# Low-order key term of the split-precision attention logits (memory and sparse heads), with its key build and its matmuls cut to half the partitions

A Trainium2 kernel in Tile, reviewed for correctness before it was run.

## The reference

~~~python
import jax, jax.numpy as jnp
from jax import lax
import numpy as np
D_MODEL = 1024
BATCH = 1
SEQ = 1024
DEPTH = 1
HG_HEADS = 4
HG_DK = 128
HG_DV = 128
HG_WIDTH = HG_HEADS * HG_DV
SA_HEADS = 4
SA_DH = 64
SA_WIDTH = SA_HEADS * SA_DH
MEM_HEADS = 4
MEM_DH = 64
MEM_WIDTH = MEM_HEADS * MEM_DH
MIX_WIDTH = HG_WIDTH + SA_WIDTH + MEM_WIDTH
IDX_HEADS = 8
IDX_DH = 64
TOPK_MAX = 256
N_MEM = 256
D_FF = -(-8 * D_MODEL // (3 * 256)) * 256
CHUNK = 64
Q_BLOCK = 128
EPS = 1e-6
IN_SIZES = (HG_HEADS * HG_DK, HG_HEADS * HG_DK, HG_WIDTH, HG_WIDTH,
            SA_WIDTH, SA_WIDTH, SA_WIDTH,
            IDX_HEADS * IDX_DH, IDX_DH, IDX_HEADS,
            MEM_WIDTH)
IN_WIDTH = sum(IN_SIZES)
kernel_name = "hgrn2_dsa_memory_hybrid_block"
f32 = jnp.float32
def rmsnorm(x, gain):
    x32 = x.astype(f32)
    y = x32 * lax.rsqrt(jnp.mean(x32 * x32, axis=-1, keepdims=True) + EPS)
    return (y * gain.astype(f32)).astype(x.dtype)
def split_in(p):
    offs, acc = [], 0
    for s in IN_SIZES[:-1]:
        acc += s
        offs.append(acc)
    return jnp.split(p, offs, axis=-1)
def to_chunks(a, B, N):
    return a.reshape(B, N, CHUNK, a.shape[2], a.shape[3]).transpose(1, 0, 3, 2, 4)
def hgrn2_mix(q, f_logit, i, g, lb, out_gain):
    B, L = q.shape[:2]
    N = L // CHUNK
    lb = lb.reshape(HG_HEADS, HG_DK)
    z = f_logit.astype(f32)
    log_f = jnp.logaddexp(jnp.log(lb), jnp.log1p(-lb) + jax.nn.log_sigmoid(z))
    k = (1.0 - lb) * jax.nn.sigmoid(-z)
    qf = jax.nn.silu(q.astype(f32))
    xs = (to_chunks(qf, B, N), to_chunks(k, B, N),
          to_chunks(i.astype(f32), B, N), to_chunks(log_f, B, N))
    causal = jnp.tril(jnp.ones((CHUNK, CHUNK), dtype=bool))
    def step(S, inp):
        qc, kc, vc, gc = inp
        b = jnp.cumsum(gc, axis=2)
        o_inter = jnp.einsum('bhck,bhkv->bhcv', qc * jnp.exp(b), S)
        diff = b[:, :, :, None, :] - b[:, :, None, :, :]
        decay = jnp.exp(jnp.where(causal[:, :, None], diff, -jnp.inf))
        A = jnp.einsum('bhtk,bhtsk,bhsk->bhts', qc, decay, kc)
        o = o_inter + jnp.einsum('bhts,bhsv->bhtv', A, vc)
        b_last = b[:, :, -1:, :]
        S = jnp.exp(b_last[:, :, 0, :])[..., None] * S + \
            jnp.einsum('bhck,bhcv->bhkv', kc * jnp.exp(b_last - b), vc)
        return S, o
    S0 = jnp.zeros((B, HG_HEADS, HG_DK, HG_DV), f32)
    _, o = lax.scan(step, S0, xs)
    o = o.transpose(1, 0, 3, 2, 4).reshape(B, L, HG_HEADS, HG_DV)
    o = rmsnorm(o, out_gain) * jax.nn.silu(g.astype(f32))
    return o.reshape(B, L, HG_WIDTH).astype(q.dtype)
def dsa_mix(q, k, v, iq, ik, iw, q_gain, k_gain):
    B, L = q.shape[:2]
    topk = min(TOPK_MAX, L // 4)
    nb = L // Q_BLOCK
    q = rmsnorm(q, q_gain).astype(f32)
    k = rmsnorm(k, k_gain).astype(f32)
    v32 = v.astype(f32)
    ik32 = ik.astype(f32)
    iw32 = iw.astype(f32) * (IDX_HEADS ** -0.5 * IDX_DH ** -0.5)
    key_pos = jnp.arange(L)
    bidx = jnp.arange(B)[:, None, None]
    def blockify(a):
        return a.reshape(B, nb, Q_BLOCK, *a.shape[2:]).swapaxes(0, 1)
    def one_block(args):
        blk, qb, iqb, iwb = args
        qpos = blk * Q_BLOCK + jnp.arange(Q_BLOCK)
        s = jnp.einsum('bqhd,bsd->bqhs', iqb.astype(f32), ik32)
        score = jnp.einsum('bqh,bqhs->bqs', iwb, jax.nn.relu(s))
        visible = key_pos[None, :] <= qpos[:, None]
        score = jnp.where(visible[None], score, -jnp.inf)
        _, idx = lax.top_k(score, topk)
        valid = idx <= qpos[None, :, None]
        kg = k[bidx, idx]
        vg = v32[bidx, idx]
        logits = jnp.einsum('bqhd,bqkhd->bhqk', qb, kg) * (SA_DH ** -0.5)
        logits = jnp.where(valid[:, None], logits, -jnp.inf)
        p = jax.nn.softmax(logits, axis=-1)
        return jnp.einsum('bhqk,bqkhd->bqhd', p, vg)
    out = lax.map(one_block, (jnp.arange(nb), blockify(q), blockify(iq), blockify(iw32)))
    return out.swapaxes(0, 1).reshape(B, L, SA_WIDTH).astype(v.dtype)
def mem_mix(qm, mem_n, w_kv, q_gain, k_gain):
    B, L = qm.shape[:2]
    km, vm = jnp.split(mem_n @ w_kv, 2, axis=-1)
    M = mem_n.shape[1]
    km = km.reshape(B, M, MEM_HEADS, MEM_DH)
    vm = vm.reshape(B, M, MEM_HEADS, MEM_DH)
    qm = rmsnorm(qm, q_gain).astype(f32)
    km = rmsnorm(km, k_gain).astype(f32)
    logits = jnp.einsum('bqhd,bmhd->bhqm', qm, km) * (MEM_DH ** -0.5)
    p = jax.nn.softmax(logits, axis=-1)
    out = jnp.einsum('bhqm,bmhd->bqhd', p, vm.astype(f32))
    return out.reshape(B, L, MEM_WIDTH).astype(mem_n.dtype)
def setup_inputs(seed: int = 0) -> dict:
    key = jax.random.key(seed)
    ks = jax.random.split(key, 16)
    nrm = jax.random.normal
    def gain(k, n):
        return 1.0 + 0.02 * nrm(k, (DEPTH, n), f32)
    return {
        "x": nrm(ks[0], (BATCH, SEQ, D_MODEL), f32),
        "mem": nrm(ks[1], (BATCH, N_MEM, D_MODEL), f32),
        "w_in": nrm(ks[2], (DEPTH, D_MODEL, IN_WIDTH), f32) * D_MODEL ** -0.5,
        "w_out": nrm(ks[3], (DEPTH, MIX_WIDTH, D_MODEL), f32) * MIX_WIDTH ** -0.5,
        "w_mem_kv": nrm(ks[4], (DEPTH, D_MODEL, 2 * MEM_WIDTH), f32) * D_MODEL ** -0.5,
        "lb_logits": nrm(ks[5], (DEPTH, HG_HEADS * HG_DK), f32),
        "norm_mix": gain(ks[6], D_MODEL),
        "norm_mem": gain(ks[7], D_MODEL),
        "norm_ffn": gain(ks[8], D_MODEL),
        "hg_out_gain": gain(ks[9], HG_DV),
        "sa_q_gain": gain(ks[10], SA_DH),
        "sa_k_gain": gain(ks[11], SA_DH),
        "mem_q_gain": gain(ks[12], MEM_DH),
        "mem_k_gain": gain(ks[13], MEM_DH),
        "w_ffn_in": nrm(ks[14], (DEPTH, D_MODEL, 2 * D_FF), f32) * D_MODEL ** -0.5,
        "w_ffn_out": nrm(ks[15], (DEPTH, D_FF, D_MODEL), f32) * D_FF ** -0.5,
    }
def reference(x, mem, w_in, w_out, w_mem_kv, lb_logits, norm_mix, norm_mem, norm_ffn,
              hg_out_gain, sa_q_gain, sa_k_gain, mem_q_gain, mem_k_gain,
              w_ffn_in, w_ffn_out):
    B, L, _ = x.shape
    lb = jnp.cumsum(jax.nn.softmax(lb_logits.astype(f32), axis=0), axis=0)
    lb = lb - lb[0:1]
    for layer in range(DEPTH):
        h = rmsnorm(x, norm_mix[layer])
        hq, hf, hi, hg, sq, sk, sv, iq, ik, iw, mq = split_in(h @ w_in[layer])
        o_hg = hgrn2_mix(hq.reshape(B, L, HG_HEADS, HG_DK), hf.reshape(B, L, HG_HEADS, HG_DK),
                         hi.reshape(B, L, HG_HEADS, HG_DV), hg.reshape(B, L, HG_HEADS, HG_DV),
                         lb[layer], hg_out_gain[layer])
        o_sa = dsa_mix(sq.reshape(B, L, SA_HEADS, SA_DH), sk.reshape(B, L, SA_HEADS, SA_DH),
                       sv.reshape(B, L, SA_HEADS, SA_DH), iq.reshape(B, L, IDX_HEADS, IDX_DH),
                       ik, iw, sa_q_gain[layer], sa_k_gain[layer])
        mem_n = rmsnorm(mem, norm_mem[layer])
        o_mem = mem_mix(mq.reshape(B, L, MEM_HEADS, MEM_DH), mem_n, w_mem_kv[layer],
                        mem_q_gain[layer], mem_k_gain[layer])
        mixed = jnp.concatenate([o_hg, o_sa, o_mem], axis=-1)
        x = x + (mixed @ w_out[layer]).astype(x.dtype)
        h = rmsnorm(x, norm_ffn[layer])
        a, b = jnp.split(h @ w_ffn_in[layer], 2, axis=-1)
        x = x + ((jax.nn.silu(a) * b) @ w_ffn_out[layer]).astype(x.dtype)
    return x
_drawn_inputs = setup_inputs
def setup_inputs(seed=0):
    import zlib
    import numpy as np
    out = dict(_drawn_inputs(seed))
    spreads = {}
    factors = {'norm_mix': 3.855,
     'norm_mem': 8.0,
     'norm_ffn': 12.241,
     'hg_out_gain': 5.856,
     'sa_q_gain': 8.0,
     'sa_k_gain': 8.0,
     'mem_q_gain': 8.0,
     'mem_k_gain': 8.0}
    for name, (base, spread) in spreads.items():
        noise = np.random.default_rng([zlib.crc32(name.encode()), seed]).standard_normal(out[name].shape)
        drawn = base * np.exp(spread * noise) if base else spread * noise
        out[name] = __import__('jax').numpy.asarray(drawn.astype(out[name].dtype))
    for name, factor in factors.items():
        out[name] = (out[name] * factor).astype(out[name].dtype)
    return out
~~~

## The kernel before

This version passed the check below.

Parts that the change does not touch are left out, as marked.

~~~python
from contextlib import ExitStack
import numpy as np
import concourse.bass as bass
import concourse.tile as tile
from concourse import mybir
from concourse._compat import with_exitstack
F32 = mybir.dt.float32
F32R = mybir.dt.float32r
BF16 = mybir.dt.bfloat16
I32 = mybir.dt.int32
U8 = mybir.dt.uint8
I8 = mybir.dt.int8
AF = mybir.ActivationFunctionType
ALU = mybir.AluOpType
AX = mybir.AxisListType
D = 1024
L = 1024
NMEM = 256
DFF = 2816
EPS = 1e-6
NEG = -1.0e30
TOPK = 256
GROUPS = (1,) * 22
IW_SCALE = 8 ** -0.5 * 64 ** -0.5
OFF_HQ, OFF_HF, OFF_HI, OFF_HG = 0, 512, 1024, 1536
OFF_SQ, OFF_SK, OFF_SV = 2048, 2304, 2560
OFF_IQ, OFF_IK, OFF_IW, OFF_MQ = 2816, 3328, 3392, 3400
C_ID, C_ONE, C_BLK2, C_TRI, C_END = 0, 128, 129, 131, 387
HELD = 832
V_MIX, V_MEM, V_FFN, V_HGO, V_SAQ, V_SAK, V_MQ, V_MK, V_LB, V_END = (
    0, 8, 16, 24, 25, 26, 27, 28, 29, 33)
@with_exitstack
def hybrid_block(ctx, tc, xT, memT, wch, wikw, wv, wkm, wvm, woa, wob, wfi, wfo,
                 vec, cst, lvl, out):
    nc = tc.nc
    V, S, G, T = nc.vector, nc.scalar, nc.gpsimd, nc.tensor
    cp = ctx.enter_context(tc.tile_pool(name="cp", bufs=1))
    hp = ctx.enter_context(tc.tile_pool(name="hp", bufs=1))
    mp = ctx.enter_context(tc.tile_pool(name="mp", bufs=1))
    xp = ctx.enter_context(tc.tile_pool(name="xp", bufs=1))
    wp = ctx.enter_context(tc.tile_pool(name="wp", bufs=4))
    tp = ctx.enter_context(tc.tile_pool(name="tp", bufs=4))
    np_ = ctx.enter_context(tc.tile_pool(name="np", bufs=2))
    pp = ctx.enter_context(tc.tile_pool(name="pp", bufs=2, space=bass.MemoryType.PSUM))
# ... lines 45 to 49 left out
    def tmp(n=512):
        return tp.tile([128, n], F32, tag="tmp", name=nm("tmp"))
    def bank(tag):
        return pp.tile([128, 512], F32, tag=tag, name=nm(tag))
    def xt(i, shape, dt=F32):
        return xp.tile(shape, dt, tag=f"x{i}", name=nm(f"x{i}_"))
    def mt(i, shape=(128, 1024)):
        return mp.tile(list(shape), F32, tag=f"m{i}", name=nm(f"m{i}_"))
    def ht(p, k, hf):
        return hp.tile([128, 512], F32R, tag=f"h{p}{k}{hf}", name=nm("h"))
    def hs(hf):
        return slice(hf * 512, hf * 512 + 512)
    def bs(b):
        return slice(b * 128, b * 128 + 128)
    packs = cp.tile([128, HELD], F32, name="packs")
    used = [0]
# ... lines 66 to 78 left out
    QUARTERS = [slice(o, o + 32) for o in range(0, 128, 32)]
# ... lines 80 to 86 left out
    def split(hi, lo, src, eng=None):
        S.activation(hi, src, AF.Copy)
        (eng or V).tensor_sub(lo, src, hi.bitcast(F32))
    def load_page(src, nk, m, dst=None):
        n = nk * m
        st = wp.tile([128, 1024], F32, tag="wst", name=nm("wst"), bufs=2)
# ... lines 93 to 95 left out
        for c0, c1 in ((0, k0 * m), (k0 * m, n)):
            hi = wp.tile([128, 512], F32R, tag="whi", name=nm("whi"))
            lo = wp.tile([128, 512], F32R, tag="wlo", name=nm("wlo"))
            split(hi[:, :c1 - c0], lo[:, :c1 - c0], st[:, c0:c1], lo_engine[0])
            parts.append((hi, lo))
        def w(p, k):
# ... lines 102 to 104 left out
    PASSES = ((0, 0), (0, 1), (1, 0))
    def narrow_rstd(dst, ss, n, w):
        abx = np_.tile([128, 3, 32], F32, tag="abx", name=nm("abx"))
# ... lines 108 to 116 left out
    def scaled_rstd(ss, n, heads, r, r2):
        w = ss.shape[1]
        rk = np_.tile([128, 8], F32, tag="rk", name=nm("rk"))[:, :w]
# ... lines 120 to 133 left out
    def gained(hi, lo, src, g):
        S.activation(hi, src, AF.Copy, scale=g)
        V.scalar_tensor_tensor(lo, src, g, hi.bitcast(F32), op0=ALU.mult, op1=ALU.subtract)
    def proj(w, M, h, evac, nk=8, by_k=False):
# ... lines 138 to 146 left out
    def load_full(src, pages):
        st = wp.tile([128, 1024], F32, tag="wst", name=nm("wst"), bufs=2)
# ... lines 149 to 159 left out
    H = [[[None, None] for _ in range(8)] for _ in range(2)]
    rn = held(8)
    rn2 = held(8)
    rrow = cp.tile([128, 1024], F32, name="rrow")
# ... lines 164 to 180 left out
    def rms_rows(acc, hf):
        ss = bank("sm")
        for j in range(4):
            T.matmul(ss[:, j:j + 1], acc[:, bs(j)], one, start=True, stop=True)
        h4 = slice(4 * hf, 4 * hf + 4)
        narrow_rstd(rn[:, h4], ss[:, :4], D, 4)
        r = bank("sm")
        token_rows(r, rn[:, h4], 1)
        S.activation(rrow[:, hs(hf)], r, AF.Copy)
    ph[0] = "idx"
    def stack(st, ps, hf, rs, gain=None):
        o = slice(64 - rs.start, 128 - rs.start)
        if gain is None:
            S.activation(st[rs, hf], ps[rs], AF.Copy)
            V.tensor_sub(st[o, hf], ps[rs], st[rs, hf].bitcast(F32))
        else:
            g = vs[rs, gain:gain + 1]
            S.activation(st[rs, hf], ps[rs], AF.Copy, scale=g)
            V.scalar_tensor_tensor(st[o, hf], ps[rs], g, st[rs, hf].bitcast(F32),
                                   op0=ALU.mult, op1=ALU.subtract)
    ROWS = (slice(0, 64), slice(64, 128))
    ik = [xt(4 + p, [128, 1024], F32R) for p in range(2)]
    iww = held(8, 8)
    def evac_ik(ps, hf):
        t = tmp()
        V.tensor_mul(t[0:64], ps[0:64], rrow[0:64, hs(hf)])
        for o in ROWS:
            S.activation(ik[0][o, hs(hf)], t[0:64], AF.Copy)
            V.tensor_sub(ik[1][o, hs(hf)], t[0:64], ik[0][0:64, hs(hf)].bitcast(F32))
        wt = tmp()
        S.activation(wt[64:72, :], ps[64:72, :], AF.Copy, scale=IW_SCALE)
        pw = bank("sm")
        for j in range(4):
            T.matmul(pw[:, 8 * j:8 * j + 8], wt[64:72, bs(j)], ident[64:72, 64:72],
                     start=True, stop=True)
        V.tensor_mul(iww[:, 4 * hf:4 * hf + 4, :],
                     pw[:, :32].rearrange("p (a b) -> p a b", a=4),
                     rn2[:, 4 * hf:4 * hf + 4].unsqueeze(2).to_broadcast([128, 4, 8]))
    iqs = [[xt(2 * t + j, [128, 2, 512], F32R) for j in range(2)] for t in range(2)]
    def evac_iq(t):
        def evac(ps, hf):
            for j in range(2):
                stack(iqs[t][j], ps, hf, ROWS[j])
        return evac
    proj(w_iq, 128, H, evac_iq(0), by_k=True)
    ph[0] = "xn"
    for hf in range(2):
        acc = rrow[:, hs(hf)]
        for k in range(8):
            squares(xs[k][:, hs(hf)], k, hf, acc)
        rms_rows(acc, hf)
        h4 = slice(4 * hf, 4 * hf + 4)
        V.tensor_mul(rn2[:, h4], rn[:, h4], rn[:, h4])
    ph[0] = "idx"
    proj(page(1), 128, H, evac_iq(1))
    proj(w_ik, 72, H, evac_ik)
    ph[0] = "mkv"
    lvf = xt(12, [128, 5, 128])
    nc.sync.dma_start(lvf, lvl)
    for o in QUARTERS:
        G.tensor_copy(lv[o], lvf[o, :, o])
        G.tensor_copy(id32[o], ident[o, o])
    mT = [xt(6 + i, [128, 4, 256]) for i in range(2)]
    for i in range(2):
        nc.sync.dma_start(mT[i], memT[:, 4 * i:4 * i + 4, :])
    ss = bank("sm")
    mn = [[xt(8 + 2 * p + i, [128, 4, 256], F32R) for i in range(2)] for p in range(2)]
    acc = tmp(256)
    for k in range(8):
        src = mT[k // 4][:, k % 4, :]
        gained(mn[0][k // 4][:, k % 4, :], mn[1][k // 4][:, k % 4, :], src,
               vs[:, V_MEM + k:V_MEM + k + 1])
        squares(src, k, 0, acc)
    for j in range(2):
        T.matmul(ss[:, j:j + 1], acc[:, bs(j)], one, start=True, stop=True)
    rm = held(2)
    rm2 = held(2)
    narrow_rstd(rm, ss[:, :2], D, 2)
    V.tensor_mul(rm2, rm, rm)
    kms = [xt(6 + m, [128, 2, 2, 256], F32R) for m in range(2)]
    vm = xt(12, [128, 2, 256])
    for m in range(2):
        w = load_page(wkm[m], 8, 128)
        ps = bank("mm")[:, :256]
        i = 0
        for pw, p in PASSES:
            for k in range(8):
                T.matmul(ps, w(pw, k), mn[p][k // 4][:, k % 4, :], start=i == 0, stop=i == 23)
                i += 1
        kr = tmp(256)
        S.activation(kr, ps, AF.Copy)
        sq = tmp(256)
        S.activation(sq, ps, AF.Square)
        ss = bank("sm")
        for j in range(2):
            T.matmul(ss[:, 2 * j:2 * j + 2], sq[:, bs(j)], blk2, start=True, stop=True)
        rk = scaled_rstd(ss[:, :4], 64, 2, rm, rm2)
        r = bank("sm")[:, :256]
        token_rows(r, rk, 2)
        V.scalar_tensor_tensor(kr, kr, vs[:, V_MK:V_MK + 1], r, op0=ALU.mult, op1=ALU.mult)
        for j in range(2):
            rs = slice(64 * j, 64 * j + 64)
            for o in (rs, slice(64 - 64 * j, 128 - 64 * j)):
                S.activation(kms[m][o, j, 0, :], kr[rs], AF.Copy)
                V.tensor_sub(kms[m][o, j, 1, :], kr[rs], kms[m][rs, j, 0, :].bitcast(F32))
    acc = [bank("lg"), bank("lg")]
    for g in range(2):
        w = load_page(wvm[g], 4, 256)
        for tt in range(2):
            i = 0
            for pw, p in PASSES:
                for k in range(4):
                    T.matmul(acc[tt][:, :256], mn[p][g][:, k, bs(tt)], w(pw, k),
                             start=g == 0 and i == 0, stop=g == 1 and i == 11)
                    i += 1
    for tt in range(2):
        S.activation(vm[:, tt, :], acc[tt][:, :256], AF.Copy, scale=rm[:, tt:tt + 1])
    ph[0] = "idx"
    scp = {b: xt(i, [128, 1024]) for b, i in ((7, 13), (6, 14), (5, 15), (4, 16), (3, 17))}
    sc = {b: scp[b][:, :128 * (b + 1)] for b in scp}
    sc[2] = scp[4][:, 640:]
    waste = {V: scp[5][:, 768:].bitcast(I8), S: scp[3][:, 512:768].bitcast(I8),
             G: scp[3][:, 768:].bitcast(I8)}
    for t2 in range(4):
        if t2 >= 2:
            iqs[t2 % 2] = [xt(2 * (t2 % 2) + j, [128, 2, 512], F32R) for j in range(2)]
            proj(page(t2), 128, H, evac_iq(t2 % 2))
        for b in range(2, 8):
            for j in range(2):
                h = 2 * t2 + j
                for c0 in range(0, 128 * (b + 1), 512):
                    c1 = min(128 * (b + 1), c0 + 512)
                    lg = bank(("lg", "rc")[j])
                    for p in range(2):
                        T.matmul(lg[:, :c1 - c0], iqs[t2 % 2][j][:, b // 4, bs(b % 4)], ik[p][:, c0:c1],
                                 start=p == 0, stop=p == 1)
                    rl = tmp()
                    S.activation(rl[:, :c1 - c0], lg[:, :c1 - c0], AF.Relu)
                    if h == 0:
                        V.tensor_scalar(sc[b][:, c0:c1], rl[:, :c1 - c0], iww[:, b, 0:1], None,
                                        op0=ALU.mult)
                    else:
                        V.scalar_tensor_tensor(sc[b][:, c0:c1], rl[:, :c1 - c0],
                                               iww[:, b, h:h + 1], sc[b][:, c0:c1],
                                               op0=ALU.mult, op1=ALU.add)
    for b in range(2, 8):
        V.tensor_add(sc[b][:, 128 * b:], sc[b][:, 128 * b:], tri[:, 128:256])
    ph[0] = "mat"
    def sums_q(ssq, ps, hf):
        sq = tmp()
        S.activation(sq, ps, AF.Square)
        pq = bank("sm")
        for j in range(4):
            T.matmul(pq[:, 2 * j:2 * j + 2], sq[:, bs(j)], blk2, start=True, stop=True)
        V.tensor_copy(ssq[:, 4 * hf:4 * hf + 4, :],
                      pq[:, :8].rearrange("p (a b) -> p a b", a=4))
    def q_scale():
        wide = lambda t: t.unsqueeze(2).to_broadcast([128, 8, 2])
        for m in range(2):
            V.tensor_mul(qrs[:, m], qsq[:, m], wide(rn2))
        flat = qrs.rearrange("p a b c -> p (a b c)")
        narrow_rstd(flat, flat, 64, 32)
        for m in range(2):
            V.scalar_tensor_tensor(qrs[:, m], qrs[:, m], 0.125, wide(rn), op0=ALU.mult,
                                   op1=ALU.mult)
    mqs = [xt(8 + h, [128, 2, 512], F32R) for h in range(4)]
    qsq = held(2, 8, 2)
    qrs = held(2, 8, 2)
    for m in range(2):
        def evac_mq(ps, hf, m=m):
            sums_q(qsq[:, m], ps, hf)
            for j in range(2):
                stack(mqs[2 * m + j], ps, hf, ROWS[j], V_MQ)
        proj(page(4 + m), 128, H, evac_mq)
    q_scale()
    M = [None] * 8
    M[6], M[7] = mt(6), mt(7)
    ph[0] = "hg"
    lbw = held(4, 5)
    lbl = vs[:, V_LB:V_LB + 4]
    V.tensor_copy(lbw[:, :, 0], lbl)
# ... lines 362 to 369 left out
    def token_major(g0):
        acc = [bank("lg"), bank("lg"), bank("sm"), bank("sm")]
        for g in range(2):
            w = load_page(wv[g0 + g], 4, 256)
# ... lines 374 to 383 left out
    def scaled_rows(dst, acc):
        for tt in range(8):
            S.activation(dst[tt // 4][:, tt % 4, :], acc[tt // 2][:, tt % 2, :], AF.Copy,
                         scale=rn[:, tt:tt + 1])
    def hgrn_v(pair):
# ... lines 389 to 393 left out
    def hgrn_proj(h):
        ph[0] = "hg"
        s = 3 * (h % 2)
        Q, K, F = (xt(s + i, [128, 1024]) for i in range(3))
# ... lines 398 to 402 left out
    def hgrn_gates(h):
        ph[0] = "hg"
        s, Q, K, F, Gt = heads[h]
        A = xt(8 + h % 2, [128, 8, 128])
# ... lines 407 to 421 left out
    def hgrn_intra(h):
        s, Q, K, F, Gt, A = heads[h]
        Ad = A[:, :, 0:32]
        def level_products():
            rc = bank("rc")
            for c in range(8):
                for o in QUARTERS:
                    sl = slice(128 * c + o.start, 128 * c + o.stop)
                    T.matmul(rc[o, 32 * c:32 * c + 32], K[:, sl], Q[:, sl], start=True, stop=True)
            return rc[:, :256].rearrange("p (c b) -> p c b", c=8)
# ... lines 432 to 439 left out
        def wide(t):
            return t.unsqueeze(1).to_broadcast([128, 8, 32])
        lg = level_products()
        for hf in range(2):
            V.tensor_mul(Q[:, hs(hf)], Q[:, hs(hf)], F[:, hs(hf)])
        V.tensor_mul(Ad, lg, wide(id32))
        yield
        for i in range(5):
            lg = level_products()
            for hf in range(2):
                descend(1 << i, hf)
            V.copy_predicated(Ad, wide(lv[:, i, :]), lg)
            yield
        for o in QUARTERS[1:]:
            S.activation(A[o, :, o], A[o, :, 0:32], AF.Copy)
            G.memset(A[o, :, 0:o.start], 0.0)
        for w in (32, 64):
# ... lines 457 to 464 left out
            for o in range(0, 128, 2 * w):
                S.activation(A[o:o + w, :, o + w:o + 2 * w],
                             rc[o:o + w, :8 * w].rearrange("p (c w) -> p c w", c=8), AF.Copy)
        tot = np_.tile([128, 8], F32, tag="tot", name=nm("tot"))
        V.tensor_copy(tot, F.rearrange("p (c w) -> p c w", c=8)[:, :, 0])
        heads[h] += (tot,)
    def hgrn_state(h):
        s, Q, K, F, Gt, A, tot = heads[h]
        Kt = xt(s + 2, [128, 2, 512])
        for hf in range(2):
            rc = bank("rc")
            for c in range(4):
                T.transpose(rc[:, bs(c)], K[:, bs(4 * hf + c)], ident)
            S.activation(Kt[:, hf], rc, AF.Copy)
        yield
        St = xt(s + 1, [128, 8, 128])
# ... lines 481 to 494 left out
        so = np_.tile([128, 8], F32, tag="so", name=nm("so"))
        ro = np_.tile([128, 8], F32, tag="ro", name=nm("ro"))
# ... lines 497 to 503 left out
        for hf in range(2):
            h4 = slice(4 * hf, 4 * hf + 4)
            pv = po[hf].rearrange("p (a b) -> p a b", a=4)
            S.activation(On[:, h4], pv, AF.Square)
            V.tensor_reduce(so[:, h4], On[:, h4], axis=AX.X, op=ALU.add)
        narrow_rstd(ro, so, 128, 8)
        for hf in range(2):
            h4 = slice(4 * hf, 4 * hf + 4)
            V.tensor_mul(On[:, h4], po[hf].rearrange("p (a b) -> p a b", a=4),
                         ro[:, h4].unsqueeze(2).to_broadcast([128, 4, 128]))
# ... lines 514 to 524 left out
    def bisect(blocks, eng, tag):
        ph[0] = "top"
        on_act = eng is S
        nb = len(blocks)
        xm = held(nb, dt=I32)
        fl = held(nb)
        ct = held(nb)
        lt = held(nb, dt=I32)
        fb = fl.bitcast(I32)
        sign = -2147483648 if on_act else 0
        if on_act:
            nx = held(nb, dt=I32)
            th = held(nb)
            for j, b in enumerate(blocks):
                V.memset(th[:, j:j + 1], float(2 * TOPK - 128 * (b + 1)))
        def count(bit=0):
            for j, b in enumerate(blocks):
                nk = 128 * (b + 1)
                if on_act:
                    S.activation(waste[S][:, :nk], sc[b], AF.Sign, bias=fl[:, j:j + 1],
                                 accum_out=ct[:, j:j + 1])
                else:
                    eng.tensor_scalar(waste[eng][:, :nk], sc[b], fl[:, j:j + 1], None,
                                      op0=ALU.is_ge, op1=ALU.add, accum_out=ct[:, j:j + 1])
            if on_act:
                V.tensor_tensor(lt, ct, th, op=ALU.is_lt)
            else:
                V.tensor_scalar(lt, ct, float(TOPK), float(1 << bit), op0=ALU.is_lt, op1=ALU.mult)
        V.memset(fl, 0.0)
        count()
        V.tensor_scalar(xm, lt, -1.0, None, op0=ALU.mult)
        V.tensor_scalar(fb, xm, (1 << 30) | sign, None, op0=ALU.bitwise_xor)
        for bit in range(30, -1, -1):
            if bit and on_act:
                V.tensor_scalar(nx, fb, 1 << (bit - 1), None, op0=ALU.bitwise_xor)
            count(bit)
            if on_act:
                V.scalar_tensor_tensor(fb, lt, bit, nx if bit else fb,
                                       op0=ALU.logical_shift_left, op1=ALU.bitwise_xor)
            else:
                V.scalar_tensor_tensor(fb, fb, (1 << bit) >> 1, lt, op0=ALU.bitwise_xor,
                                       op1=ALU.bitwise_xor)
        if on_act:
            V.tensor_scalar(fb, fb, sign, None, op0=ALU.bitwise_xor)
        g = held(nb)
        d = held(nb)
        if on_act:
            for j, b in enumerate(blocks):
                nk = 128 * (b + 1)
                V.tensor_scalar(waste[V][:, :nk], sc[b], fl[:, j:j + 1], None,
                                op0=ALU.is_gt, op1=ALU.add, accum_out=g[:, j:j + 1])
            V.tensor_scalar(g, g, float(TOPK), None, op0=ALU.is_ge)
            V.scalar_tensor_tensor(d, fl, -1.0, fl, op0=ALU.mult, op1=ALU.max)
            V.tensor_scalar(d, d, 5.9604652e-08, 1.1754944e-38, op0=ALU.mult, op1=ALU.max)
            V.tensor_mul(d, d, g)
            V.tensor_add(fl, fl, d)
        for j, b in enumerate(blocks):
            nk = 128 * (b + 1)
            gt, eq = waste[V][:, :nk], waste[G][:, :nk]
            V.tensor_scalar(gt, sc[b], fl[:, j:j + 1], None, op0=ALU.is_gt, op1=ALU.add,
                            accum_out=g[:, j:j + 1])
            G.tensor_scalar(eq, sc[b], fl[:, j:j + 1], None, op0=ALU.is_equal)
            V.tensor_scalar(d[:, j:j + 1], g[:, j:j + 1], -1.0, float(TOPK), op0=ALU.mult,
                            op1=ALU.add)
            V.tensor_tensor_scan(sc[b], eq, eq, 0.0, ALU.add, ALU.bypass)
            V.scalar_tensor_tensor(sc[b], sc[b], d[:, j:j + 1], eq, op0=ALU.is_le, op1=ALU.mult)
            V.scalar_tensor_tensor(sc[b], gt, -1.0, sc[b], op0=ALU.add, op1=ALU.add)
            G.tensor_scalar(sc[b], sc[b], -NEG, 0.0, op0=ALU.mult, op1=ALU.add)
    def memory_attention():
        ph[0] = "mat"
        Pm, PTm = mt(2, (128, 2, 2, 256)), mt(3, (128, 2, 2, 2, 128))
        for b in range(8):
            for m in range(2):
                P, PT = Pm[:, m], PTm[:, m]
                lg = bank("lg").rearrange("p (j k) -> p j k", j=2)
                for j in range(2):
                    for p in range(2):
                        T.matmul(lg[:, j, :], mqs[2 * m + j][:, b // 4, bs(b % 4)],
                                 kms[m][:, j, p, :], start=p == 0, stop=p == 1)
                mx = np_.tile([128, 2], F32, tag="mx", name=nm("mx"))
                sm = np_.tile([128, 2], F32, tag="sm", name=nm("sm"))
                V.tensor_reduce(mx, lg, axis=AX.X, op=ALU.max)
                V.scalar_tensor_tensor(mx, mx, -1.0, qrs[:, m, b, :], op0=ALU.mult, op1=ALU.mult)
                for j in range(2):
                    S.activation(P[:, j, :], lg[:, j, :], AF.Exp, bias=mx[:, j:j + 1],
                                 scale=qrs[:, m, b, j:j + 1], accum_out=sm[:, j:j + 1])
                V.reciprocal(sm, sm)
                for j in range(2):
                    G.tensor_scalar(P[:, j, :], P[:, j, :], sm[:, j:j + 1], 1.0, op0=ALU.mult,
                                    op1=ALU.mult)
                tb = bank("rc").rearrange("p (j k q) -> p j k q", j=2, k=2)
                for j in range(2):
                    for kb in range(2):
                        T.transpose(tb[:, j, kb, :], P[:, j, bs(kb)], ident)
                if m == 0:
                    S.activation(PT, tb, AF.Copy)
                else:
                    V.tensor_copy(PT, tb)
                po = bank("sm")
                for kb in range(2):
                    for j in range(2):
                        h = 2 * m + j
                        T.matmul(po[ROWS[j], 0:128], vm[:, kb, 64 * h:64 * h + 64], PT[:, j, kb, :],
                                 start=kb == 0, stop=kb == 1, skip_group_check=True)
                S.activation(M[6 + m][:, bs(b)], po[:, 0:128], AF.Copy)
    kr = []
    def sparse_keys():
        ph[0] = "sap"
        kr.extend((mt(4), mt(5)))
        for m in range(2):
            def evac_k(ps, hf, m=m):
                o = kr[m][:, hs(hf)]
                S.activation(o, ps, AF.Copy)
                sq = tmp()
                S.activation(sq, ps, AF.Square)
                ss = bank("sm")
                for j in range(4):
                    T.matmul(ss[:, 2 * j:2 * j + 2], sq[:, bs(j)], blk2, start=True, stop=True)
                h4 = slice(4 * hf, 4 * hf + 4)
                rk = scaled_rstd(ss[:, :8], 64, 2, rn[:, h4], rn2[:, h4])
                r = bank("sm")
                token_rows(r, rk, 2)
                V.scalar_tensor_tensor(o, o, vs[:, V_SAK:V_SAK + 1], r, op0=ALU.mult, op1=ALU.mult)
            proj(page(18 + m), 128, H, evac_k)
    sv, sqr = [], []
    def sparse_values():
        ph[0] = "sap"
        sv.extend((xt(6, [128, 4, 256]), xt(7, [128, 4, 256])))
        scaled_rows(sv, token_major(4))
    def sparse_queries():
        ph[0] = "sap"
        sqr.append(xt(12, [128, 1024]))
        def evac_q0(ps, hf):
            sums_q(qsq[:, 0], ps, hf)
            S.activation(sqr[0][:, hs(hf)], ps, AF.Copy)
        proj(page(20), 128, H, evac_q0)
    hgrn_v(0)
    memory_attention()
    hgrn_proj(0)
    hgrn_gates(0)
    run(hgrn_intra(0))
    hgrn_proj(1)
    hgrn_gates(1)
    sparse_queries()
    run(hgrn_state(0))
    sparse_values()
    hgrn_proj(2)
    run(hgrn_intra(1))
    hgrn_v(1)
    run(hgrn_state(1))
    hgrn_gates(2)
    run(hgrn_intra(2))
    hgrn_proj(3)
    hgrn_gates(3)
    sparse_keys()
    bisect((7, 4), V, "v")
    run(hgrn_state(2))
    bisect((6, 5, 3, 2), S, "s")
    qst = [[None, None] for _ in range(4)]
    def evac_q1(ps, hf):
        sums_q(qsq[:, 1], ps, hf)
        for j in range(2):
            qst[2 + j][hf] = ht(0, 2 + j, hf)
            stack(qst[2 + j][hf].unsqueeze(1), ps, 0, ROWS[j], V_SAQ)
    ph[0] = "sap"
    proj(page(21), 128, H, evac_q1)
    kst = [[[None, None], [None, None]] for _ in range(4)]
    for hf in range(2):
        for m in range(2):
            for j in range(2):
                h = 2 * m + j
                if m == 0:
                    qst[h][hf] = ht(0, h, hf)
                    stack(qst[h][hf].unsqueeze(1), sqr[0][:, hs(hf)], 0, ROWS[j], V_SAQ)
                for p in range(2):
                    kst[h][p][hf] = ht(1 - p, h + 4 * p, hf)
                src = kr[m][ROWS[j], hs(hf)]
                for o, e in ((ROWS[j], V), (ROWS[1 - j], G)):
                    S.activation(kst[h][0][hf][o], src, AF.Copy)
                    e.tensor_sub(kst[h][1][hf][o], src, kst[h][0][hf][ROWS[j]].bitcast(F32))
    q_scale()
    ph[0] = "sat"
    M[4], M[5] = mt(4), mt(5)
    po_tag = ["mm"]
    def sa_logits(t):
        b, h = t["b"], t["h"]
        nk = 128 * (b + 1)
        m, j = h // 2, h % 2
        i = t["i"]
        mask = sc[b] if b >= 2 else tri[:, 128 * (1 - b):256]
        P = t["P"] = xt((0, 1, 12)[i % 3], [128, 1024])
        mx = t["mx"] = np_.tile([128, 3], F32, tag="mz", name=nm("mz"), bufs=5)
        for c in range(0, (nk + 511) // 512):
            c0, c1 = 512 * c, min(nk, 512 * c + 512)
            lg = bank("lg")
            for p in range(2):
                T.matmul(lg[:, :c1 - c0], qst[h][b // 4][:, bs(b % 4)],
                         kst[h][p][c][:, :c1 - c0], start=p == 0, stop=p == 1)
            V.tensor_tensor_reduce(P[:, c0:c1], lg[:, :c1 - c0], mask[:, c0:c1], 1.0,
                                   -3.0e38, ALU.add, ALU.max, mx[:, c:c + 1])
        rq = t["rq"] = qrs[:, m, b, j:j + 1]
        if nk > 512:
            V.tensor_max(mx[:, 0:1], mx[:, 0:1], mx[:, 1:2])
        V.scalar_tensor_tensor(mx[:, 0:1], mx[:, 0:1], -1.0, rq, op0=ALU.mult, op1=ALU.mult)
    def sa_exp(t):
        P, mx, nk = t["P"], t["mx"], 128 * (t["b"] + 1)
        S.activation(P[:, :nk], P[:, :nk], AF.Exp, bias=mx[:, 0:1], scale=t["rq"],
                     accum_out=mx[:, 2:3])
    def sa_scale(t):
        P, mx, nk = t["P"], t["mx"], 128 * (t["b"] + 1)
        V.reciprocal(mx[:, 2:3], mx[:, 2:3])
        G.tensor_scalar(P[:, :nk], P[:, :nk], mx[:, 2:3], 1.0, op0=ALU.mult, op1=ALU.mult)
    def sa_turn(t):
        P, b, i = t["P"], t["b"], t["i"]
        PT = t["PT"] = xt((2, 8)[i % 2] if b == 7 else (2, 8, 13)[i % 3], [128, 8, 128])
        for g0 in range(0, b + 1, 4):
            g1 = min(b + 1, g0 + 4)
            tb = bank("sm")
            for kb in range(g0, g1):
                T.transpose(tb[:, bs(kb - g0)], P[:, bs(kb)], ident)
            tv = tb[:, :128 * (g1 - g0)].rearrange("p (a b) -> p a b", b=128)
            if g0 == 0:
                S.activation(PT[:, g0:g1, :], tv, AF.Copy)
            else:
                V.tensor_copy(PT[:, g0:g1, :], tv)
    PTs = {}
    def sa_out(t):
        b, h = t["b"], t["h"]
        m, j = h // 2, h % 2
        PTs[j] = t["PT"]
        if j == 0:
            return
        po = bank(po_tag[0])
        for kb in range(b + 1):
            for j in range(2):
                T.matmul(po[ROWS[j], 0:128],
                         sv[kb // 4][:, kb % 4, 128 * m + 64 * j:128 * m + 64 * j + 64],
                         PTs[j][:, kb, :], start=kb == 0, stop=kb == b, skip_group_check=True)
        S.activation(M[4 + m][:, bs(b)], po[:, 0:128], AF.Copy)
    def pipeline(items, stages):
        for s in range(len(items) + len(stages) - 1):
            order = list(enumerate(stages))
            for d, stage in order:
                if 0 <= s - d < len(items):
                    stage(items[s - d])
            yield
    def sparse_attention():
        items = [dict(b=b, h=h, i=4 * n + h) for n, b in enumerate(range(7, -1, -1))
                 for h in range(4)]
        return pipeline(items, (sa_logits, lambda t: (sa_exp(t), sa_scale(t)), sa_turn, sa_out))
    lo_engine[0] = V
    MX = [[[None, None] for _ in range(8)] for _ in range(2)]
    x1 = [None] * 8
    def split_mixed(k, place):
        for hf in range(2):
            for p in range(2):
                MX[p][k][hf] = place(p, hf)
            split(MX[0][k][hf], MX[1][k][hf], M[k][:, hs(hf)])
        x1[k] = mt(k)
        nc.sync.dma_start(x1[k], xT[bs(k), :])
    def in_x(i):
        t = [xt(i[hf], [128, 2, 512], F32R) for hf in range(2)]
        return lambda p, hf: t[hf][:, p]
    def evac_add(m, ps, hf):
        V.tensor_add(x1[m][:, hs(hf)], x1[m][:, hs(hf)], ps)
    KA, KB = (0, 1, 2, 6, 7), (3, 4, 5)
    EARLY = (6, 7)
    def fillers():
        for f in (hgrn_intra(3), hgrn_state(3)):
            ph[0] = "hg"
            for _ in f:
                yield
                ph[0] = "hg"
        po_tag[0] = "rc"
# ... lines 799 to 805 left out
        MA = [[MX[p][k] for k in KA] for p in range(2)]
# ... lines 807 to 816 left out
    MA = [[MX[p][k] for k in KA] for p in range(2)]
# ... lines 818 to 820 left out
    def load_rows(src, tiles):
        st = wp.tile([128, 1024], F32, tag="wst", name=nm("wst"), bufs=2)
# ... lines 823 to 833 left out
    NJ = DFF // 128
    NP = NJ // 2
    dp = ctx.enter_context(tc.tile_pool(name="dp", bufs=1, space=bass.MemoryType.DRAM))
    def spare(tag, shape=(128, 512)):
        return dp.tile(list(shape), F32, tag=tag, name=tag)
# ... lines 839 to 843 left out
    PLACE = {B11: (0, 1, 2, 6), B21: (7, 8, ((0, 7, 0), (0, 7, 1)), ((1, 3, 0), (1, 3, 1))),
# ... lines 845 to 852 left out
    HB = [[None] * 4 for _ in range(7)]
    def operand(u, k, src, gain=None):
        t = HB[u][k] = place(u, k)
        if gain is None:
            S.activation(t[0], src, AF.Copy)
            return V.tensor_sub(t[1], src, t[0].bitcast(F32)).ins
        else:
# ... lines 860 to 862 left out
    def wst():
        return wp.tile([128, 1024], F32, tag="wst", name=nm("wst"), bufs=2)
# ... lines 865 to 889 left out
    for hf in range(2):
        for m in (0, 4, 1, 5, 2, 6, 3, 7):
# ... lines 892 to 907 left out
            elif m < 4:
                V.tensor_sub(xh(m, 0), xh(m, 1), xh(m, 0))
                S.activation(xh(m, 0), xh(m, 0), AF.Copy, scale=gains(m))
                operand(T1, m, xh(m, 0))
            else:
                operand(B22, m - 4, xh(m, 1), gains(m))
            squares(xh(m, hf), 0 if m == 0 else 1, hf, rrow[:, hs(hf)])
            if hf and m < 4:
                S.activation(xh(m, 1), xh(m, 1), AF.Copy, scale=gains(m))
            if hf and m >= 4:
                k = m - 4
# ... lines 919 to 928 left out
    def weights(src):
        t = [wp.tile([128, 512], F32R, tag=g, name=nm(g)) for g in ("whi", "wlo")]
# ... lines 931 to 940 left out
    def snap(ps):
        t = tmp()
        S.activation(t, ps, AF.Copy)
        return t
    r0, r1 = rrow[:, hs(0)], rrow[:, hs(1)]
    gq = {}
    for j in range(NJ):
        if j:
            fetch_tile(j)
            first = sum_tile(j)
            if j == 1:
                tc.add_manual_dep(first, formed.name, mybir.DependencyInfo(
# ... lines 953 to 956 left out
        (c11, c12), (c21, c22) = (halves(mt(2 + i)) for i in range(2))
        pa = bank("lg")
        product(pa, weights(a11), B11, True)
        p1 = snap(pa)
# ... lines 961 to 1001 left out
    PAGES = (0, 1, 2, 6, 7, 8, 4, 9, 11, 3, 5, 10)
    RAW = (16, 17, 12, 13, 14, 15)
    wo_ = {}
    for n, j in enumerate([2 * i for i in range(NP)] + [2 * i + 1 for i in range(NP)]):
        if n < 12:
            wo_[j] = halves(xt(PAGES[n], [128, 1024]))
        else:
            i, hf = divmod(n - 12, 2)
            wo_[j] = tuple(hp.tile([128, 512], F32, tag=f"h{p}{3 + i}{hf}", name=nm("h"))
# ... lines 1011 to 1020 left out
    s2s = [hp.tile([128, 512], F32, tag=f"h{i % 2}{i // 4}{i // 2 % 2}", name=nm("h"))
# ... lines 1022 to 1038 left out
    def moved(src):
        n = ring[0] % 4
        ring[0] += 1
        if n < 2:
            t = wp.tile([128, 1024], F32R, tag="wst", name=nm("wst"), bufs=2)
        else:
            t = mp.tile([128, 1024], F32R, tag=f"m{4 + n}", name=nm("m"))
# ... lines 1046 to 1097 left out
    ba = [bank(t) for t in ("mm", "mm", "sm", "sm")]
    bb = [bank(t) for t in ("lg", "lg", "rc", "rc")]
    c = four(0, 0, 0)
    outward(B11, ba, True, c(False))
    outward(B21, bb, True, c(True))
    c12, c22 = four(2, 0, 1), four(0, 4, 1)
    outward(T2, ba, False, c12(False))
    bb = [bank(t) for t in ("lg", "lg", "rc", "rc")]
    outward(T1, bb, True, c22(False))
    outward(T3, ba, False, c22(True))
    outward(B22, bb, False, c12(True))
    outward(T4, ba, False, four(4, 4, 0)(True))
def _pages(w, c0, width, nk=8):
    p = w[:, c0:c0 + width].reshape(-1, 128, width)
    return np.ascontiguousarray(p.transpose(1, 0, 2).reshape(128, -1))
def _layout(x, mem, w_in, w_out, w_mem_kv, lb_logits, norm_mix, norm_mem, norm_ffn,
# ... lines 1114 to 1160 left out
_ARGS = ("xT", "memT", "wch", "wikw", "wv", "wkm", "wvm", "woa", "wob", "wfi", "wfo", "vec",
         "cst", "lvl")
def kernel(**inputs):
# ... lines 1164 to 1167 left out
    args = [nc.dram_tensor(k, arrays[k].shape, mybir.dt.from_np(arrays[k].dtype),
                           kind="ExternalInput").ap() for k in _ARGS]
    out = nc.dram_tensor("out", (D, L), F32, kind="ExternalOutput").ap()
# ... lines 1171 to 1175 left out
~~~

## The change

Each head's query tile holds the rounded query in its own 64 partitions and the rounding remainder in the other 64. One full-height matmul against a key tile holding the rounded key twice gives both hi·hi and lo·hi. The second matmul only needs hi·lo, so the key remainder is now built once, in the head's own 64 rows, and the second matmul contracts over those rows alone. This drops the negligible lo·lo product, halves the remainder subtractions for both attention paths, and takes the second half of that work off GpSimd in the sparse path.

~~~diff
--- before.py
+++ after.py
@@ -281,9 +281,9 @@
         for j in range(2):
             rs = slice(64 * j, 64 * j + 64)
             for o in (rs, slice(64 - 64 * j, 128 - 64 * j)):
                 S.activation(kms[m][o, j, 0, :], kr[rs], AF.Copy)
-                V.tensor_sub(kms[m][o, j, 1, :], kr[rs], kms[m][rs, j, 0, :].bitcast(F32))
+            V.tensor_sub(kms[m][rs, j, 1, :], kr[rs], kms[m][rs, j, 0, :].bitcast(F32))
     acc = [bank("lg"), bank("lg")]
     for g in range(2):
         w = load_page(wvm[g], 4, 256)
         for tt in range(2):
@@ -597,11 +597,11 @@
             for m in range(2):
                 P, PT = Pm[:, m], PTm[:, m]
                 lg = bank("lg").rearrange("p (j k) -> p j k", j=2)
                 for j in range(2):
-                    for p in range(2):
-                        T.matmul(lg[:, j, :], mqs[2 * m + j][:, b // 4, bs(b % 4)],
-                                 kms[m][:, j, p, :], start=p == 0, stop=p == 1)
+                    for p, rs in ((0, slice(0, 128)), (1, ROWS[j])):
+                        T.matmul(lg[:, j, :], mqs[2 * m + j][rs, b // 4, bs(b % 4)],
+                                 kms[m][rs, j, p, :], start=p == 0, stop=p == 1)
                 mx = np_.tile([128, 2], F32, tag="mx", name=nm("mx"))
                 sm = np_.tile([128, 2], F32, tag="sm", name=nm("sm"))
                 V.tensor_reduce(mx, lg, axis=AX.X, op=ALU.max)
                 V.scalar_tensor_tensor(mx, mx, -1.0, qrs[:, m, b, :], op0=ALU.mult, op1=ALU.mult)
@@ -698,11 +698,12 @@
                     stack(qst[h][hf].unsqueeze(1), sqr[0][:, hs(hf)], 0, ROWS[j], V_SAQ)
                 for p in range(2):
                     kst[h][p][hf] = ht(1 - p, h + 4 * p, hf)
                 src = kr[m][ROWS[j], hs(hf)]
-                for o, e in ((ROWS[j], V), (ROWS[1 - j], G)):
-                    S.activation(kst[h][0][hf][o], src, AF.Copy)
-                    e.tensor_sub(kst[h][1][hf][o], src, kst[h][0][hf][ROWS[j]].bitcast(F32))
+                o = ROWS[j]
+                for r in (o, ROWS[1 - j]):
+                    S.activation(kst[h][0][hf][r], src, AF.Copy)
+                V.tensor_sub(kst[h][1][hf][o], src, kst[h][0][hf][o].bitcast(F32))
     q_scale()
     ph[0] = "sat"
     M[4], M[5] = mt(4), mt(5)
     po_tag = ["mm"]
@@ -716,11 +717,11 @@
         mx = t["mx"] = np_.tile([128, 3], F32, tag="mz", name=nm("mz"), bufs=5)
         for c in range(0, (nk + 511) // 512):
             c0, c1 = 512 * c, min(nk, 512 * c + 512)
             lg = bank("lg")
-            for p in range(2):
-                T.matmul(lg[:, :c1 - c0], qst[h][b // 4][:, bs(b % 4)],
-                         kst[h][p][c][:, :c1 - c0], start=p == 0, stop=p == 1)
+            for p, rs in ((0, slice(0, 128)), (1, ROWS[j])):
+                T.matmul(lg[:, :c1 - c0], qst[h][b // 4][rs, bs(b % 4)],
+                         kst[h][p][c][rs, :c1 - c0], start=p == 0, stop=p == 1)
             V.tensor_tensor_reduce(P[:, c0:c1], lg[:, :c1 - c0], mask[:, c0:c1], 1.0,
                                    -3.0e38, ALU.add, ALU.max, mx[:, c:c + 1])
         rq = t["rq"] = qrs[:, m, b, j:j + 1]
         if nk > 512:
~~~

## The check

The check is the build for the chip, then a run in the instruction-level simulator with its race detector on. The run must end, and the outputs must be finite and agree with the reference within bounds. The ways it can end:

A. it passes
B. a data race: two accesses to the same memory (SBUF, PSUM or DRAM) that nothing orders, a PSUM bank conflict among them
C. a semaphore race: a wait that different increments can meet, or an increment or clear that is not ordered with a wait and can change what the wait sees
D. deadlock or hang: instructions wait on each other for ever, whether the build finds the cycle, the simulator stops, or the run times out
E. NaN or inf turns up in an output or on the way
F. wrong values: finite, but they differ from the reference by more than the check allows
G. a read of memory that was never written or still holds another tile's data, or an access out of bounds
H. the build refuses the kernel: no space, an operand or instruction that the hardware rules do not allow, or a check of the builder such as low-precision accumulation
I. the chip stops the program with an error

## The review, before the run

**Unwritten halves (main risk).** `kms[m][other, j, 1, :]` and the other half of `kst[h][1][hf]` are no longer written, so any read of them would be a read of memory that was never written or still holds another tile's data.
- The visible readers are the two logit matmuls. With `(1, ROWS[j])` they take `kms[m][rs, j, 1, :]` and `kst[h][1][c][rs, ...]`, exactly the written rows.
- Pass 0 uses `slice(0, 128)` with p=0. Both halves of that plane are still written, by `for o in (rs, slice(64 - 64 * j, ...))` and by `for r in (o, ROWS[1 - j])`.
- For j=1, memory writes remainder rows 64..127 and reads `ROWS[1]`, which is 64..127. The sparse path agrees, since h = 2m+j on both sides.
- Later tiles on the `h…` tags are new tiles with their own writes. No whole-tile read of the old ones is shown.

**Which query half meets the remainder.** `stack(st, ps, hf, rs, ...)` puts the rounded query at `st[rs]` and its remainder at `st[o]`, with o the opposite half. `mqs[2*m+j]` and `qst[2*m+j]` are both built with `ROWS[j]`. Row range `ROWS[j]` in pass 1 is therefore q_hi against k_lo. The opposite half would have given lo·lo and lost hi·lo; that mistake is not made.

**Ordering.** The remainder subtraction reads `kms[m][rs, j, 0, :]` after ScalarE writes it. In the sparse path it reads `kst[h][0][hf][o]`, written when r = o. Tile sees these overlaps and adds the waits. Matmul reads of a row range overlap the recorded writes. Dropping the GpSimd writer removes an edge and adds none.

**Slots.** Every `ht(1 - p, h + 4 * p, hf)` tile is still allocated and first written in the same code order: high by ScalarE, then low by VectorE. The H tiles on those tags are last used by `proj(page(21), ...)` before this loop. Tile counts do not change, so no new slot cycle appears.

**PSUM.** Pass 0 has `start`, covers all 128 output partitions and sets the bits. Pass 1 still has 128 stationary columns and the same output slice, so it accumulates everywhere.
- In memory attention, j=1's `start` clears the bits of the shared bank only after j=0 has stopped. j=0's data stays, as before.
- Two different half-height row tiles writing one bank together could collide. In the shared bank the order is full, rows 0–63, full, rows 64–127, so a full-height matmul separates the halves. Same-bank accesses keep their order. Each sparse `lg` bank sees only one half.

**Operand rules.** Both matmul operands start at the same partition, 0 or 64, which are legal row-tile starts. `wt[64:72, bs(j)]` against `ident[64:72, 64:72]` is already a short contraction from partition 64 with 128 output columns, but in float32. Here the operands are float32r. The Trainium skill's PSUM page says float32r forces the full column group. The output here has all 128 columns, so that is met, and no stated rule limits the row group. Of everything in the change, this half-height float32r matmul deserves the least trust.

**VectorE inputs.** `src` and `kst[h][0][hf][o]` start in the same quadrant, as do `kr[rs]` and `kms[m][rs, ...]`.

**Python scope.** `rs` is local in `memory_attention` and `sa_logits`. The new outer `r` and `o` reuse names the outer body already assigned, and `rms_rows` binds its own `r`. `e` disappears and no later use is shown.

**Numerics.** With gains near 8, |q| and |k| are about 64, so a logit is at most about 512 after the 0.125. Even if the rounded part kept only 8 bits, lo·lo has standard deviation about 4e-5 in the logit. That is harmless in a softmax. `PASSES` already omits this term for the projections. The top-k index scores, where tiny errors could flip a selection, are untouched.

Chances: A 88%, B 2%, C 0.5%, D 1%, E 1%, F 2%, G 1.5%, H 3.5%, I 0.5%.
Forecast: A

## The result

The version failed with a data race.

~~~text
PsumBankConflict: PSUM bank conflict (core 0): PE WRITE(mat_lg384_1863) and the earlier PE WRITE(mat_lg384_1863) both use PSUM bank 5, partitions 0-31, and nothing orders them: the earlier instruction is PE instruction #836 and engine PE is only synchronized with PE instructions through #658. PSUM collision: two Tensor Engine matmuls from different row tiles (stationary operands at SBUF partitions 0 and 64, tiling mode 64x128) write the same PSUM bank quadrant (partitions 0-127 and 0-127) without ordering. The PE array runs different row tiles of one tiling mode concurrently; on trn2 this is NRT error 1004 (PSUM_COLLISION) at 4 or more fp32 columns per matmul and silently wrong sums at 1-2 columns. Order the two with a semaphore wait, or put them on different banks. (neuron-cc's scheduler fences such pairs, in a pass concourse does not run; Tile serializes the accesses to each PSUM bank.)
Prior Instruction I-1865 :  PE Matmult out=[dt.float32@mat_lg384_1863_set:[[512, 128], [1, 256]]] in=[dt.float32r@mkv_x6_113_582_set+256:[[1024, 64], [1, 256]], dt.float32r@mat_x8_337_1434_set:[[1024, 64], [1, 128]]] start_tensor_calc=False stop_tensor_calc=True tile_size=(64, 128) tile_position=(0, 0) 
Current Instruction I-1867 :  PE Matmult out=[dt.float32@mat_lg384_1863_set+256:[[512, 128], [1, 256]]] in=[dt.float32r@mkv_x6_113_582_set+66304:[[1024, 64], [1, 256]], dt.float32r@mat_x9_338_1435_set+65536:[[1024, 64], [1, 128]]] start_tensor_calc=False stop_tensor_calc=True tile_size=(64, 128) tile_position=(64, 0)  update:S[PE_49]+=4
~~~

## The repair

A later version passed the same check. Against the failing version:

~~~diff
--- before.py
+++ after.py
@@ -276,19 +276,19 @@
             T.matmul(ss[:, 2 * j:2 * j + 2], sq[:, bs(j)], blk2, start=True, stop=True)
         rk = scaled_rstd(ss[:, :4], 64, 2, rm, rm2)
         r = bank("sm")[:, :256]
         token_rows(r, rk, 2)
         V.scalar_tensor_tensor(kr, kr, vs[:, V_MK:V_MK + 1], r, op0=ALU.mult, op1=ALU.mult)
         for j in range(2):
             rs = slice(64 * j, 64 * j + 64)
             for o in (rs, slice(64 - 64 * j, 128 - 64 * j)):
                 S.activation(kms[m][o, j, 0, :], kr[rs], AF.Copy)
-            V.tensor_sub(kms[m][rs, j, 1, :], kr[rs], kms[m][rs, j, 0, :].bitcast(F32))
+                V.tensor_sub(kms[m][o, j, 1, :], kr[rs], kms[m][rs, j, 0, :].bitcast(F32))
     acc = [bank("lg"), bank("lg")]
     for g in range(2):
         w = load_page(wvm[g], 4, 256)
         for tt in range(2):
             i = 0
             for pw, p in PASSES:
                 for k in range(4):
                     T.matmul(acc[tt][:, :256], mn[p][g][:, k, bs(tt)], w(pw, k),
                              start=g == 0 and i == 0, stop=g == 1 and i == 11)
@@ -592,21 +592,21 @@
             G.tensor_scalar(sc[b], sc[b], -NEG, 0.0, op0=ALU.mult, op1=ALU.add)
     def memory_attention():
         ph[0] = "mat"
         Pm, PTm = mt(2, (128, 2, 2, 256)), mt(3, (128, 2, 2, 2, 128))
         for b in range(8):
             for m in range(2):
                 P, PT = Pm[:, m], PTm[:, m]
                 lg = bank("lg").rearrange("p (j k) -> p j k", j=2)
                 for j in range(2):
-                    for p, rs in ((0, slice(0, 128)), (1, ROWS[j])):
-                        T.matmul(lg[:, j, :], mqs[2 * m + j][rs, b // 4, bs(b % 4)],
-                                 kms[m][rs, j, p, :], start=p == 0, stop=p == 1)
+                    for p in range(2):
+                        T.matmul(lg[:, j, :], mqs[2 * m + j][:, b // 4, bs(b % 4)],
+                                 kms[m][:, j, p, :], start=p == 0, stop=p == 1)
                 mx = np_.tile([128, 2], F32, tag="mx", name=nm("mx"))
                 sm = np_.tile([128, 2], F32, tag="sm", name=nm("sm"))
                 V.tensor_reduce(mx, lg, axis=AX.X, op=ALU.max)
                 V.scalar_tensor_tensor(mx, mx, -1.0, qrs[:, m, b, :], op0=ALU.mult, op1=ALU.mult)
                 for j in range(2):
                     S.activation(P[:, j, :], lg[:, j, :], AF.Exp, bias=mx[:, j:j + 1],
                                  scale=qrs[:, m, b, j:j + 1], accum_out=sm[:, j:j + 1])
                 V.reciprocal(sm, sm)
                 for j in range(2):
~~~

## Which parts matter

Each of these was run through the same check:

- only the part of the repair at lines 285 to 285 (from `V.tensor_sub(kms[m][rs, j, 1, :], kr[rs], kms[m][rs, j, 0, :].bitcast(`) of the failing version: failed with a data race, as before
- only the part of the repair at lines 601 to 603 (from `for p, rs in ((0, slice(0, 128)), (1, ROWS[j])):`) of the failing version: read memory that it had not written, or went out of bounds ("RuntimeError: Attempt to read data for sbuf tensor mkv_x6_113_582 (id: 107) accessed memory that's potentially conflicting with /   - mkv_x6_97_515 (line 55, id: 92)")

## Why

**The fault.** In `memory_attention`, both heads of a pair share one PSUM bank. `lg = bank("lg").rearrange("p (j k) -> p j k", j=2)` gives j=0 columns 0–255 and j=1 columns 256–511. The changed line `for p, rs in ((0, slice(0, 128)), (1, ROWS[j])):` makes the second matmul of each head contract over 64 partitions: 0–63 for j=0 and 64–127 for j=1. These are two row tiles of the 64x128 tiling mode. Both write partitions 0–127 of the same bank.

The printed operands identify the pair.
- The prior instruction reads `mkv_x6_113_582_set+256`, which is j=0, p=1, since p steps 256. Its query is `mat_x8_337_1434_set` at offset 0, and its tile position is (0, 0).
- The current one reads offset 66304 = 64·1024 + 512 + 256, which is partition 64, j=1, p=1. Its query is `mat_x9_338_1435_set+65536`, which is row 64, column 0, and its tile position is (64, 0).
- Tag x6 is `kms[0]`, and x8 and x9 are `mqs[0]` and `mqs[1]`, all at query block 0. So this is the first trip, b=0, m=0.

In code order that trip issues j=0 full height, j=0 rows 0–63, j=1 full height, j=1 rows 64–127. The two reported matmuls are the second and fourth. The third stands between them, but it is not a semaphore wait. The tool says the earlier matmul is PE instruction #836 while PE is synchronized only through #658. Disjoint columns do not help, because the rule is per bank and quadrant. Before the change all four matmuls had full height, so no two row tiles met.

**The repair.** Returning to `for p in range(2):` with `[:, ...]` operands removes the race. Every logit matmul of memory attention is full height again, so the pair of row tiles no longer exists. This is a cure, at the price of the saving in this path.

Line 285, moved back inside the `for o` loop and writing `kms[m][o, j, 1, :]`, fills the other half of the remainder plane. It has no part in the race: alone, it failed with the same race. It is still required, because the full-height second matmul reads that half. With only the matmul lines restored, the run stopped on a read of `mkv_x6_113_582`, reported as potentially conflicting with `mkv_x6_97_515`. By the code, `mT[0]` is the x6 tile that comes before `kms[0]` in that phase.

**What is innocent.** The sparse path stays as changed in the passing version: its `kst` build and its `(1, ROWS[j])` matmuls in `sa_logits`. There each `lg` tile belongs to one head, so it takes a full-height matmul and one half before VectorE reads it. A half-height float32r matmul is therefore accepted by this check.

**Not settled.** The tool text says Tile serializes accesses to each PSUM bank, yet these two were unordered; nothing shown explains that. A bank per head in memory attention, or a semaphore wait between the two halves, would keep the shorter contraction. Both follow the tool's advice and were not run.

## On a chip

The Trainium skill's PSUM page reports, from measurement, that two TensorE writes from different row tiles of one tiling mode into one bank and quadrant raise error 1004 at 4 or more fp32 columns, and these matmuls have 256 each. That makes harm on a chip plausible, but nothing shown measures the case with a full-height matmul issued between the two, so whether this exact sequence collides is open.

## The review in hindsight

The review found the right hazard and then closed it wrongly: "In the shared bank the order is full, rows 0–63, full, rows 64–127, so a full-height matmul separates the halves. Same-bank accesses keep their order." It took issue order on one engine, plus an instruction in between, for ordering. Nothing shown supplies that: the code names no wait between the four matmuls, the tool found none that orders the pair, and no skill page says that a full-array matmul fences two row tiles.

The PSUM page, quoting AWS's tiling guide, says row tiles may not access one bank at the same time and that software must synchronize them. Set beside `bank("lg").rearrange("p (j k) -> p j k", j=2)` and `ROWS[j]`, that should have left the suspicion open and put far more than 2% on B. The review's own next sentence, "Each sparse `lg` bank sees only one half", marked the difference that decided the result.

It instead gave least trust to the half-height float32r matmul as an operand. The sparse path uses the same form in the version that passed. Its checks of the unwritten halves and of which query half meets the remainder were sound.

## What to carry to other kernels

When a change cuts a matmul's contraction to part of the partitions, list every matmul that writes the same PSUM bank and note the start partition of each one's stationary operand. Two different row tiles of one tiling mode on one bank and quadrant need a wait or an explicit drain between them, or separate banks. Program order, disjoint columns and a full-height matmul in between did not count as ordering here. When such a cut is undone, undo any cut to its operand build too, or the wider matmul reads bytes that its operand tile never wrote.
